# A change to a kernel

A Trainium2 kernel in raw Bass. Each change is traced through the code before it is run; then its result is given, and at the end why.

## The inputs

From the reference program:

~~~python
D_MODEL = 1024
BATCH = 1
SEQ = 256
DEPTH = 2
HEAD_DIM = 64
A_HEADS = D_MODEL // 256
B_HEADS = D_MODEL // 256
C_HEADS = D_MODEL // 128
A_WIDTH = A_HEADS * HEAD_DIM
B_WIDTH = B_HEADS * HEAD_DIM
C_WIDTH = C_HEADS * HEAD_DIM
D_MIX = A_WIDTH + B_WIDTH + C_WIDTH
CHUNK = 128
LN_EPS = 1e-5
RW_DECAY_LORA = 64
RW_A_LORA = 64
RW_GATE_LORA = 128
GN_EPS = 64e-5
C_KV_GROUPS = 2
C_Q_PER_GROUP = C_HEADS // C_KV_GROUPS
C_KV_WIDTH = C_KV_GROUPS * HEAD_DIM
CMP_BLOCK = 32
CMP_STRIDE = 16
CMP_HIDDEN = 2 * HEAD_DIM
SLC_BLOCK = 64
SLC_TOPK = 16
WINDOW = 512
Q_BLOCK = 128
NEG_INF = -1e30
FORCE = 1e4
ROPE_THETA = 500000.0
ROPE_DIM = HEAD_DIM // 4
D_FF = 2816
N_EXPERTS = 8
TOP_K = 2
PLE_DIM = 256
RMS_EPS = 1e-6
N_DENSE = (DEPTH + 1) // 2
N_MOE = DEPTH // 2
A_SIZES = (A_WIDTH, A_WIDTH)
B_SIZES = (B_WIDTH, B_WIDTH, B_WIDTH, RW_DECAY_LORA, RW_A_LORA, RW_GATE_LORA)
C_SIZES = (C_WIDTH,) + (C_KV_WIDTH,) * 6 + (3 * C_HEADS,)
A_COLS = 2 * A_WIDTH
NA_HEADS = 8
def setup_inputs(seed=0):
    out = dict(first_inputs(seed))
    for name, value in second_inputs(seed + 1).items():
        if name != "x":
            out[name + "_2"] = value
    return out
def setup_inputs(seed=0):
    import zlib
    import numpy as np
    out = dict(_drawn_inputs(seed))
    spreads = {}
    factors = {'b_gate_2': 8.0,
     'final_g_2': 7.627,
     'na_rpb_2': 12.928,
     'diff_lambda_2': 5.977,
     'diff_subln_g_2': 4.792,
     'gqa_sink_2': 8.0,
     'router_b': 3.525}
    for name, (base, spread) in spreads.items():
        noise = np.random.default_rng([zlib.crc32(name.encode()), seed]).standard_normal(out[name].shape)
        drawn = base * np.exp(spread * noise) if base else spread * noise
        out[name] = __import__('jax').numpy.asarray(drawn.astype(out[name].dtype))
    for name, factor in factors.items():
        out[name] = (out[name] * factor).astype(out[name].dtype)
    return out
~~~

## The kernel

This version passes the check below. Parts that the changes do not touch are left out, as marked.

~~~python
from contextlib import ExitStack
import math
import numpy as np
import concourse.bass as bass
from concourse import mybir
F32 = mybir.dt.float32
F32R = mybir.dt.float32r
I32 = mybir.dt.int32
ACT = mybir.ActivationFunctionType
ALU = mybir.AluOpType
AX = mybir.AxisListType
P = 128
DM = 1024
SEQ = 256
NBLK = SEQ // P
KT = DM // P
HD = 64
DFF = 2816
FT = DFF // P
CH = FT // 2
NE = 8
# ... lines 22 to 36 left out
SLOTS = 9
SLAB = 2048
# ... lines 39 to 44 left out
        self.sem, self.base, self.step = ctx.enter_context(nc.semaphore(name)), 0, step
# ... lines 46 to 51 left out
        self.counter, self.base, self.names, self.at = counter, counter.base, list(names), 0
# ... lines 53 to 60 left out
    half, exact = 16, 8
# ... lines 62 to 66 left out
def shape_constants():
# ... lines 68 to 77 left out
    lo = np.clip(col - 8, 0, 48)
# ... lines 79 to 99 left out
    c["eye64"] = s == u
    for lev in range(NLEV):
        b = 1 << lev
# ... lines 103 to 109 stand in the diff
CONST_AT = {}
for _name, _v in sorted(shape_constants().items(), key=lambda item: item[0] not in KEPT):
    CONST_AT[_name] = (sum(w for _, _, w in CONST_AT.values()), _v.shape[0], _v.shape[1])
CONST_W = sum(w for _, _, w in CONST_AT.values())
KEPT_W = sum(CONST_AT[_name][2] for _name in KEPT)
class WeightRing:
# ... lines 116 to 123 left out
    def slab(self, n, inner):
        rows = SLAB // inner
# ... lines 126 to 133 left out
    def stream(self, sp, name, used, stop=None):
        first, last = self.range[name]
# ... lines 136 to 147 left out
class Core:
    def __init__(self, nc, ctx, arg):
# ... lines 150 to 159 left out
        self.psum = ctx.enter_context(nc.psum_tensor("psum", [P, 8 * 512], F32))
        self.bank = [self.psum[:, 512 * i:512 * (i + 1)] for i in range(8)]
        sig = lambda name, step=1: Signal(nc, ctx, name, step)
# ... lines 163 to 170 left out
        self.split_hi, self.split_lo, self.hid_high = sig("split_hi"), sig("split_lo"), sig("hid_high")
# ... lines 172 to 178 left out
        self.moe = MoeSignals(nc, ctx)
# ... lines 180 to 184 left out
    def sb(self, name, shape, dt=F32):
        return self.ctx.enter_context(self.nc.sbuf_tensor(name, shape, dt))
    def tmp(self, ctx, name, shape, dt=F32):
        self.count += 1
        return ctx.enter_context(self.nc.sbuf_tensor(f"{name}_{self.count}", shape, dt))
    def c(self, name):
        at, rows, width = CONST_AT[name]
        if at < KEPT_W:
            return self.const[0:rows, at:at + width]
        return self.const1[0:rows, at - KEPT_W:at - KEPT_W + width]
def as_f(ap):
    return ap.bitcast(F32)
def add_square(K, blk, part, n_parts, out):
    width = DM // n_parts
    K.n_sums = n_parts
# ... lines 200 to 204 left out
    K.left_square = (blk, part, n_parts)
# ... lines 206 to 217 left out
    at = 0
    for n, rows in table:
# ... lines 220 to 247 left out
    return np.concatenate([parts[name] for name, _ in PARAMS], axis=1)
def row_to_all(t, offset, n, parts=P):
    return bass.AP(tensor=t.tensor, offset=offset, ap=[[0, parts], [1, n]])
# ... lines 251 to 292 left out
class NormTurn:
    def __init__(self, K, ctx, gain_at, cols, banks, parts=None):
        self.K, self.banks, self.parts, self.n_sums = K, banks, parts, K.n_sums
# ... lines 296 to 299 left out
        at = SEQ if self.banks[kt] in self.banks[0:kt] else 0
        return self.K.bank[self.banks[kt]][:, at:at + SEQ]
    def sum(self, v):
        K = self.K
        K.nc.vector.tensor_reduce(self.stat[:, 0, :], K.sums[:, :, 0:self.n_sums], AX.X, ALU.add).then_inc(K.norm_summed.sem, 1)
    def root(self, a):
        K = self.K
# ... lines 307 to 310 left out
        K = self.K
        v.wait_ge(*K.norm_root(1))
        link(v, K.dve_chain, K.nc.vector.reciprocal(self.stat[:, 2, :], self.stat[:, 1, :]))
        for blk in range(NBLK):
            K.nc.vector.tensor_scalar(self.diag[:, blk, :], K.c("ident"), self.stat[:, 2, blk:blk + 1], None,
                                      ALU.mult).then_inc(K.norm_diag.sem, 1)
    def turn(self, t, kt):
        K = self.K
# ... lines 319 to 321 left out
        for blk in range(NBLK):
# ... lines 323 to 327 left out
    def high(self, a, kt):
        K = self.K
# ... lines 330 to 332 left out
        K = self.K
# ... lines 334 to 339 left out
        K = self.K
# ... lines 341 to 343 left out
        for blk in range(NBLK):
            last = K.nc.tensor.transpose(self.out(kt)[:, blk * P:(blk + 1) * P], K.h[:, blk, kt * P:(kt + 1) * P], K.c("ident"))
        last.then_inc(K.norm_turned.sem, 1)
    def done_raw(self):
        K = self.K
# ... lines 349 to 351 left out
        K = self.K
# ... lines 353 to 366 left out
class SplitSlabs:
    def __init__(self, K, ctx, name, used, slots=2, widths=None, tiles=None, places=None):
        self.K, self.used, self.widths, self.tiles = K, used, widths or {}, tiles or {}
        first, until = K.weights.range[name]
        self.places = [first + n for n in places or range(until - first)]
        self.count, self.slots = len(self.places), slots
        self.parts = [K.tmp(ctx, n, [P, slots, SLAB], F32R) for n in ("slab_high", "slab_low")]
        self.hi, self.lo = K.split_hi.base, K.split_lo.base
# ... lines 375 to 377 left out
    def raw(self, n):
        width, tiles = self.widths.get(n, 256), self.tiles.get(n, KT)
        return self.K.weights.slab(self.places[n], width)[:, 0:tiles, :]
    def pieces(self, t, n):
        return [t[:, k:k + 2, :] for k in range(0, KT, 2)] if n == 0 else [t]
    def high(self, a, n):
# ... lines 384 to 397 left out
        for k, (out, raw) in enumerate(zip(self.pieces(self.of(self.parts[0], 0), 0), self.pieces(self.raw(0), 0))):
# ... lines 399 to 403 left out
        for k, (out, raw, hi) in enumerate(pieces):
# ... lines 405 to 423 left out
def dense_ffn_stage(K, name, weight, factor, gain_at, cols, at_sync=lambda sp: None, leave=False):
# ... lines 425 to 427 left out
    up, silu, hid, down = K.up_done, K.silu_done, K.hidden_done, K.down_done
# ... lines 429 to 440 left out
        gate, gate_sum, lift = (K.tmp(ctx, n, [P, 3, SEQ]) for n in ("gate_act", "gate_sum", "lift"))
        hidden = K.tmp(ctx, "hidden", [P, 3, SEQ])
        hid_hi = K.tmp(ctx, "hid_hi", [P, 3, SEQ], F32R)
        hid_lo = K.tmp(ctx, "hid_lo", [P, 3, SEQ], F32R)
        high = K.tmp(ctx, "weight_high", [P, 2, 3, KT * P], F32R)
        low = K.tmp(ctx, "weight_low", [P, 2, 3, KT * P], F32R)
# ... lines 447 to 543 left out
                    nc.tensor.wait_ge(*act_done("rows"))
# ... lines 545 to 683 left out
        sb = lambda name, shape, dt=F32: ctx.enter_context(K.nc.sbuf_tensor(name, shape, dt))
        self.params = sb("layer_params", [P, PARAMS_W])
        at, view = 0, {}
# ... lines 687 to 701 left out
        self.table = sb("bias_table", [32, 12])
        self.bias_rows = sb("bias_rows", [12, 512])
    def new_mixer(self, K, ctx):
        sb = lambda name, shape: K.tmp(ctx, name, shape)
# ... lines 706 to 726 left out
    hi, mid = 6.28125, float(np.float32(two_pi - 6.28125))
    low = two_pi - hi - mid
# ... lines 729 to 733 left out
        L = lambda ins: link(v, K.dve_chain, ins)
# ... lines 735 to 738 left out
        for part in (hi, mid, low):
# ... lines 740 to 784 left out
        sb = lambda n, shape: K.tmp(ctx, n, shape)
# ... lines 786 to 789 left out
        S = SplitSlabs(K, ctx, name, used=lambda n: made(DENSE_JOBS[n]), widths={11: 24}, places=[place_of(n) for n in range(12)])
# ... lines 791 to 808 left out
        sig, run, a_rate = (NL[:, n, :, :] for n in range(3))
# ... lines 810 to 812 left out
        low, gate_in = low_gate[0:HD, 0:SEQ], low_gate[:, SEQ:2 * SEQ]
# ... lines 814 to 826 left out
        ident = lambda par: K.c("ident")[quad(par), quad(par)]
# ... lines 828 to 830 left out
        bank = K.bank
# ... lines 832 to 840 left out
        dve = Steps(K.dve_step, ["low", "gate", "squares", "run", "run_prev", "clamped", "v", "inputs", ("mask", 0), "AkT",
                                 ("X", 1, 0), ("X", 1, 1), ("X", 2, 0), ("X", 2, 1), "gm_var", ("X", 3, 0), ("X", 3, 1), "RbT",
                                 "v_normed", ("X", 4, 0), ("X", 4, 1), "RkT", ("X", 5, 0), ("X", 5, 1), ("X", 6, 0), ("X", 6, 1)]
                    + [(n, c) for c in chunks for n in ("rhs", "S") if (n, c) != ("S", NRC - 1)] + ["gn_var"])
# ... lines 845 to 986 left out
                        last = nc.tensor.transpose(out[:, b * 24:(b + 1) * 24], gateT[:, b * P:(b + 1) * P], K.c("ident")[0:24, 0:24])
# ... lines 988 to 1262 left out
                    nc.vector.tensor_tensor(old, old, bank[2 + h][:, at * SEQ:512], ALU.subtract).then_inc(*dve.mark(("X", i + 1, h)))
# ... lines 1264 to 1436 left out
    for kt in range(4):
# ... lines 1438 to 1445 left out
def nsa_stage(K, T, layer, leave):
# ... lines 1447 to 1458 left out
    half = lambda t, j: t[j * HD:(j + 1) * HD]
# ... lines 1460 to 1462 left out
    with ctx:
        sb = lambda nm, shape: K.tmp(ctx, nm, shape)
# ... lines 1465 to 1467 left out
        hid = T.cmp_hidden
# ... lines 1469 to 1492 left out
        def gate_of(u):
# ... lines 1494 to 1685 left out
class MoeSignals:
    def __init__(self, nc, ctx):
        sig = lambda name, step=1: Signal(nc, ctx, name, step)
# ... lines 1689 to 1694 stand in the diff
        self.silu, self.hid, self.turned = sig("moe_silu"), sig("moe_hidden"), sig("moe_turned")
        self.hid_high, self.hid_low = sig("moe_hid_high"), sig("moe_hid_low")
# ... lines 1697 to 1702 stand in the diff
    with ctx:
        rows = K.tmp(ctx, "hn_rows", [P, NBLK, DM])
        def first_loads(sp):
            for c in range(3):
                for k, w in enumerate(("moe_w1", "moe_w3", "moe_w2")):
                    sp.dma_start(K.ring_buf[:, 3 * c + k, :], arg[w][c]).then_inc(K.moe.slab[3 * c + k].sem, 16)
        slot_of = K.tmp(ctx, "slot_of", [P, NBLK, 2 * NE])
        gate_of = K.tmp(ctx, "gate_of", [P, NBLK, 2 * NE])
        table = K.tmp(ctx, "item_table", [1, 32], I32)
        place, backT = K.tmp(ctx, "place", [P, NBLK, P]), K.tmp(ctx, "backT", [P, NBLK, P])
        def gather(kts):
            for kt in kts:
                for blk in range(NBLK):
                    last = nc.tensor.matmul(K.bank[5 + kt // 4][:, (kt % 4) * P:(kt % 4 + 1) * P],
# ... lines 1717 to 1724 stand in the diff
    with ctx:
        sb = lambda name, shape: K.tmp(ctx, name, shape)
        be = [P, NBLK, NE]
        stat, gain_rows = sb("stat", [P, 3, NBLK]), sb("ffn_gain_rows", [P, DM])
        hT, router = sb("hT", [P, NBLK, KT, P]), sb("scaled_router", [P, KT, NE])
# ... lines 1730 to 1737 stand in the diff
        dve = Steps(K.dve_step, ["sums", "router", ("copied", 1), ("copied", 3), "rows", "gap", "chosen"])
        wide = lambda s: s.unsqueeze(2).broadcast_to(be)
        rank = K.c("rank").rearrange("p (b e) -> p b e", e=NE)
        turned = lambda b: hT[:, b // 2, 4 * (b % 2):4 * (b % 2) + 4, :].rearrange("p a b -> p (a b)")
        by_expert, sums_at = K.bank[4], K.bank[7]
        gain = vec_at(VEC1, "g_ffn", layer)
        with nc.Block() as block:
# ... lines 1745 to 1753 left out
                        last = nc.tensor.transpose(K.bank[b][:, j * P:(j + 1) * P], K.h[:, b // 2, kt * P:(kt + 1) * P], K.c("ident"))
# ... lines 1755 to 1773 left out
            def _(s):
# ... lines 1775 to 1777 left out
                for b in (0, 2):
                    s.wait_ge(*pe(("turned", b)))
                    nc.scalar.activation(turned(b), K.bank[b][:, :], ACT.Copy).then_inc(*act.mark(("copied", b)))
# ... lines 1781 to 1784 left out
            def _(v):
                L = lambda ins: link(v, K.dve_chain, ins)
                tt = lambda out, x, y, op: L(nc.vector.tensor_tensor(out, x, y, op))
                nc.vector.tensor_reduce(stat[:, 1, :], K.sums[:, :, 0:K.n_sums], AX.X, ALU.add).then_inc(*dve.mark("sums"))
# ... lines 1789 to 1795 stand in the diff
                for b in (1, 3):
                    v.wait_ge(*pe(("turned", b)))
                    nc.vector.tensor_copy(turned(b), K.bank[b][:, :]).then_inc(*dve.mark(("copied", b)))
# ... lines 1799 to 1826 left out
                pair = lambda at: sums_at[:, at * NE:(at + 2) * NE].rearrange("p (b e) -> p b e", e=NE)
                tt(first[:, :, :], pair(0), a, ALU.subtract)
                tt(first[:, :, :], pair(2), first[:, :, :], ALU.add)
                L(nc.vector.scalar_tensor_tensor(first[:, :, :], first[:, :, :], 1000.0, a, ALU.add, ALU.mult))
                for half in range(2):
                    L(nc.vector.tensor_scalar(slot_of[:, :, half * NE:(half + 1) * NE], first[:, :, :], 1000.0 + P * half, None, ALU.subtract))
                    if half == 0:
# ... lines 1834 to 1858 stand in the diff
    UP_A, UP_B, W2 = range(3)
    HALF = SLAB // 2
    LAST = CH - 1
    names = ("moe_w1", "moe_w3", "moe_w2")
    ctx = ExitStack()
    with ctx:
        sb = lambda name, shape, dt=F32: K.tmp(ctx, name, shape, dt)
        weighed = sb("weighed", [P, NBLK, P])
        x_parts = [sb(n, [P, KT, P], F32R) for n in ("expert_x_high", "expert_x_low")]
        w_parts = [sb(n, [P, 3, SLAB], F32R) for n in ("expert_w_high", "expert_w_low")]
# ... lines 1869 to 1875 stand in the diff
        BACK, ADD_BANKS = K.bank[7], (5, 6, 7, 5)
        with nc.Block() as block:
            @block.sync
            def _(sp):
# ... lines 1880 to 1884 left out
                items = sp.value_load(count_at, min_val=NE, max_val=MAX_ITEMS)
# ... lines 1886 to 1896 left out
                for c in range(CH - 3, CH):
                    for k in range(3):
                        sp.wait_ge(low[k].sem, items * 2 * CH + 2 * (c + 1))
# ... lines 1900 to 1903 left out
                W.stop_at = None
            @block.tensor
            def _(t):
# ... lines 1907 to 1913 stand in the diff
                        t.wait_ge(low[k].sem, i * 2 * CH + (2 * (CH + c) + half + 1))
                        hi, lo = (part(n, k, half).rearrange("p (a b) -> p a b", b=512) for n in range(2))
                        for j in range(2):
                            kt = 4 * k + 2 * half + j
                            for m, (x, w) in enumerate(((0, hi), (0, lo), (1, hi))):
                                last = nc.tensor.matmul(out, x_parts[x][:, kt, :], w[:, j, :], start=(kt == 0 and m == 0),
                                                        stop=(kt == KT - 1 and m == 2))
                        last.then_inc(used[k].sem, 1)
# ... lines 1922 to 1924 left out
                        last = nc.tensor.transpose(K.bank[4][:, j * P:(j + 1) * P], hidden[:, j * P:(j + 1) * P], K.c("ident"))
                    last.then_inc(M.turned.sem, 1)
                def down(c, i):
# ... lines 1928 to 1930 left out
                    for j in range(2):
# ... lines 1932 to 1937 left out
                        last.then_inc(used[W2].sem, 1)
                def scatter(i):
                    t.wait_ge(M.y_out.sem, i + 1)
                    t.wait_ge(M.back_out.sem, i + 1)
                    for n in range(4):
                        blk, half = divmod(n, 2)
                        if n == 3:
# ... lines 1945 to 1954 stand in the diff
                            turn(c - 1, i)
# ... lines 1956 to 1973 stand in the diff
                def hi(c, k, half, i):
                    if half == 0:
                        a.wait_ge(M.slab[slot(c, k)].sem, i * (16 * LOADS[c % 3]) + 16 * (c // 3 + 1))
                    a.wait_ge(used[k].sem, i * 2 * CH + (2 * c + half + 1))
                    nc.scalar.activation(part(0, k, half), raw(c, k, half), ACT.Copy).then_inc(high[k].sem, 1)
                def x_high(half, i):
                    a.wait_ge(M.gathered.sem, i * 2 + (half + 1))
                    nc.scalar.activation(x_parts[0][:, 4 * half:4 * half + 4, :].rearrange("p a b -> p (a b)"),
                                         K.bank[5 + half][:, :], ACT.Copy).then_inc(M.x_high.sem, 1)
# ... lines 1983 to 1997 stand in the diff
                        if c < LAST:
                            hi(c + 1, UP_A, 0, i)
                        if c:
                            turned(c - 1, i)
# ... lines 2002 to 2004 left out
                        a.wait_ge(used[UP_B].sem, i * 2 * CH + (2 * c + 4))
                        nc.scalar.activation(gate[:, c % 2, :], K.bank[2 + c % 2][:, 0:256], ACT.Silu).then_inc(M.silu.sem, 1)
                        if c < LAST:
                            hi(c + 1, UP_B, 1, i)
                        if c:
# ... lines 2010 to 2019 stand in the diff
                for n in range(4):
                    a.wait_ge(M.added.sem, items * 4 + (n + 1))
                    add_square(K, n // 2, n % 2, 2, K.bank[n][:, :])
            @block.vector
            def _(v):
                def lo(c, k, half, i):
                    v.wait_ge(high[k].sem, i * 2 * CH + (2 * c + half + 1))
                    nc.vector.tensor_tensor(part(1, k, half), raw(c, k, half), as_f(part(0, k, half)),
                                            ALU.subtract).then_inc(low[k].sem, 1)
                def put_in_place(i):
                    j = v.value_load(table[0:1, bass.ds(i + MAX_ITEMS, 1)], min_val=0, max_val=2 * NE - 1)
# ... lines 2031 to 2040 stand in the diff
                    xs = [x[:, 4 * half:4 * half + 4, :].rearrange("p a b -> p (a b)") for x in x_parts]
                    v.wait_ge(M.x_high.sem, i * 2 + (half + 1))
                    nc.vector.tensor_tensor(xs[1], K.bank[5 + half][:, :], as_f(xs[0]), ALU.subtract).then_inc(M.x_low.sem, 1)
                def turned(c, i):
                    v.wait_ge(M.hid_high.sem, i * CH + (c + 1))
                    nc.vector.tensor_tensor(hid_parts[1][:, :], K.bank[4][:, 0:256], as_f(hid_parts[0][:, :]),
                                            ALU.subtract).then_inc(M.hid_low.sem, 1)
                def add(i):
                    for n in range(4):
                        blk, half = divmod(n, 2)
# ... lines 2051 to 2058 stand in the diff
                    for k in (UP_B, W2):
                        for half in range(2):
                            lo(0, k, half, i)
                    for c in range(CH):
# ... lines 2063 to 2069 left out
                        v.wait_ge(M.silu.sem, i * CH + (c + 1))
                        nc.vector.tensor_tensor(hidden[:, :], gate[:, c % 2, :], K.bank[2 + c % 2][:, 256:512],
                                                ALU.mult).then_inc(M.hid.sem, 1)
                        if c < LAST:
                            lo(c + 1, UP_B, 1, i)
                        if c:
                            for half in range(2):
                                lo(c, W2, half, i)
# ... lines 2078 to 2086 stand in the diff
    first, _ = W.range[name]
    n_slabs = DM // 256
    proj_bank = (4, 5, 0, 1)
    parts = [(0, (0, 1), 6), (1, (0, 1), 7), (2, (0, 1), 2), (3, (0,), 3), (3, (1,), 4)]
    count, every = len(parts), range(len(parts))
    ctx = ExitStack()
    with ctx:
        hn = hn_parts(K, ctx)
        norm = NormTurn(K, ctx, vec_at(VEC1, "g_ple", layer), K.cols1, (0, 1, 2, 3, 0, 1, 2, 3), hn)
        S = SplitSlabs(K, ctx, name, used=lambda n: pe(("gate", n)))
        S.count = n_slabs
        gate = K.tmp(ctx, "ple_gate", [P, DM // 256, NBLK * SEQ])
# ... lines 2099 to 2101 left out
        act = Steps(K.act_step, [("gate", i) for i in every])
        dve = Steps(K.dve_step, [("mixed", i) for i in every])
        rows = lambda b: slice(b * SEQ, (b + 1) * SEQ)
# ... lines 2105 to 2197 left out
        sb = lambda name, shape, dt=F32: K.tmp(ctx, name, shape, dt)
# ... lines 2199 to 2209 left out
    return bass.AP(tensor=arg["skew_scratch"].tensor, offset=head * 512 + P - 1, ap=[[12 * 512 - 1, P], [512, n], [1, T5W]])
# ... lines 2211 to 2215 left out
    for half in range(2):
# ... lines 2217 to 2231 left out
PIECE_AT = [sum(PIECES_OF[:i]) for i in range(len(MIXER_JOBS) + 1)]
PIECE_OWNER = [i for i, n in enumerate(PIECES_OF) for _ in range(n)]
PIECE_SLOTS = 6
FIRST_STEP_JOB = 6
N_UNITS = 24
def mixer_stage(K, T, name, layer):
# ... lines 2238 to 2249 left out
    at = lambda blk: slice(blk * P, (blk + 1) * P)
# ... lines 2251 to 2255 left out
    with ctx:
# ... lines 2257 to 2259 left out
        high, low = (sb(n, [P, PIECE_SLOTS, SLAB // 2], F32R) for n in ("slab_high", "slab_low"))
        gate, half_bias = sb("branch_gate", [P, 3, 2, SEQ]), sb("half_bias", [P, 24])
# ... lines 2262 to 2296 left out
        def weights_at(i, kt):
            q = PIECE_AT[i] + kt // 4
            hi, lo = high_piece(q), low_piece(q)
            return [t[:, (kt % 4) * 256:(kt % 4 + 1) * 256] for t in (hi, lo)]
        def score_of(u, j):
            kind, blk, p = kind_of(u), blk_of(u), pair_of(u)
# ... lines 2303 to 2305 left out
        def bias_of(u):
            kind, blk, p = kind_of(u), blk_of(u), pair_of(u)
# ... lines 2308 to 2312 left out
        def rows_of(u, j, kb):
            kind, p = kind_of(u), pair_of(u)
# ... lines 2315 to 2323 left out
        with nc.Block() as block:
            @block.sync
            def _(sp):
# ... lines 2327 to 2329 left out
                used = lambda n: split_done(PIECE_AT[n + 1] - 1)
# ... lines 2331 to 2338 left out
            def _(t):
# ... lines 2340 to 2350 left out
                def out_product(i, half):
# ... lines 2352 to 2356 left out
                    for blk in blocks:
                        for part in range(2):
                            cols = slice(part * 512, (part + 1) * 512)
                            hi, lo = high_piece(q)[:, cols], low_piece(q)[:, cols]
# ... lines 2361 to 2367 left out
                def dense(i, half):
                    kind, b, n = jobs[i]
# ... lines 2370 to 2931 left out
~~~

## The check

Each version is built for the chip and then run in the instruction-level simulator with its race detector on. The run must end, and the outputs must be finite and agree with the reference within bounds. A version can fail by a data race, a semaphore race, a deadlock, NaN or inf, wrong values, a read of memory that it has not written, or a refusal by the build. The simulator fills memory that was never written with NaN and refuses most reads of bytes that still belong to an earlier tile.

## Change 1, to the kernel above

~~~diff
--- before.py
+++ after.py
@@ -103,7 +103,9 @@
         c[f"level{lev}"] = (s // (2 * b) == u // (2 * b)) & (s // b < u // b)
     c["in_chunk"] = np.broadcast_to(np.arange(SEQ) % RC != 0, (P, SEQ))
     c["slot"] = np.broadcast_to(i[None, :], (P, P))
-    c["item"] = np.repeat(np.arange(NE + 3), NE)[None, :]
+    c["slot_half"] = np.broadcast_to(i[None, :] % (P // 2), (P, P))
+    c["item"] = np.repeat(1 + np.arange(NE + 3), 2 * NE)[None, :]
+    c["candidate"] = np.arange(2 * NE)[None, :]
     c["rank"] = np.broadcast_to(np.tile(8.0 - np.arange(NE), NBLK), (P, NBLK * NE))
     return {name: np.asarray(v, np.float32) for name, v in c.items()}
 KEPT = ("ident", "ones", "na_mask")
@@ -1689,6 +1691,7 @@
         self.slab = [sig(f"expert_slab{s}", 16) for s in range(SLOTS)]
         self.placed, self.weighed, self.gathered = sig("placed"), sig("weighed"), sig("gathered")
         self.x_high, self.x_low = sig("x_high"), sig("x_low")
+        self.sums_out = sig("expert_sums_out")
         self.high = [sig(f"expert_high{k}") for k in range(3)]
         self.low = [sig(f"expert_low{k}") for k in range(3)]
         self.used = [sig(f"expert_used{k}") for k in range(3)]
@@ -1697,6 +1700,8 @@
         self.y_out, self.scattered, self.added = sig("y_out"), sig("scattered"), sig("added")
         self.back_turned, self.back_out = sig("back_turned"), sig("back_out")
 MAX_ITEMS = NE + 3
+FEW = P // 2
+COUNT_AT, TAIL_AT = 2 * MAX_ITEMS, 2 * MAX_ITEMS + 1
 def moe_stage(K, T, layer):
     nc, arg = K.nc, K.arg
     ctx = ExitStack()
@@ -1717,8 +1722,15 @@
                                             rows[:, blk, kt * P:(kt + 1) * P], place[:, blk, :], start=(blk == 0), stop=(blk == 1))
                 if kt % 4 == 3:
                     last.then_inc(K.moe.gathered.sem, 1)
+        def gather_few():
+            for kt in range(KT):
+                for blk in range(NBLK):
+                    last = nc.tensor.matmul(K.bank[5][:, kt * FEW:(kt + 1) * FEW], rows[:, blk, kt * P:(kt + 1) * P],
+                                            place[:, blk, 0:FEW], start=(blk == 0), stop=(blk == 1))
+                if kt % 4 == 3:
+                    last.then_inc(K.moe.gathered.sem, 1)
         moe_route(K, T, layer, rows, slot_of, gate_of, table, place, backT, gather, first_loads)
-        moe_experts(K, slot_of, gate_of, table, place, backT, gather)
+        moe_experts(K, slot_of, gate_of, table, place, backT, gather, gather_few)
 def moe_route(K, T, layer, rows, slot_of, gate_of, table, place, backT, gather, first_loads):
     nc, M = K.nc, K.moe
     ctx = ExitStack()
@@ -1730,8 +1742,11 @@
         lg, first, second, chosen = sb("logits", be), sb("first", be), sb("second", be), sb("chosen", [P, 1 + NBLK, NE])
         a = chosen[:, 1:1 + NBLK, :]
         m = sb("route_max", [P, 4, NBLK])
-        counts = sb("counts", [P, 5, NE])
-        it = sb("items", [1, 3, MAX_ITEMS, NE])
+        both = [1, 2, 2 * NE]
+        tokens, valid = sb("half_tokens", [1, 2 * NE]), sb("half_valid", [1, 2 * NE])
+        kind, kinds_to, at = sb("item_kind", both), sb("kinds_to", both), sb("item_at", both)
+        first_cand, keep, pairs = sb("first_candidate", [1, 2 * NE]), sb("scan_keep", both), sb("pairs", [1, 4])
+        it = sb("items", [1, MAX_ITEMS, 2 * NE])
         num = sb("item_numbers", [1, 32])
         pe = Steps(K.pe_step, [("turned", b) for b in range(4)] + ["logits", "places"])
         act = Steps(K.act_step, ["root", ("copied", 0), ("copied", 2), "exp"])
@@ -1789,7 +1804,12 @@
                 nc.vector.tensor_tensor(router[:, :, :], T.router, K.cols1[:, gain:gain + KT].unsqueeze(2).broadcast_to([P, KT, NE]),
                                         ALU.mult).then_inc(*dve.mark("router"))
                 nc.vector.memset(chosen[:, 0, :], 0.0)
-                nc.vector.memset(counts[:, 3, :], 1.0)
+                nc.vector.memset(valid[:, :], 1.0)
+                nc.vector.memset(first_cand[:, :], 0.0)
+                L(nc.vector.memset(keep[:, :, :], 1.0))
+                nc.vector.memset(valid[:, 0:1], 0.0)
+                nc.vector.memset(first_cand[:, 0:1], 1.0)
+                nc.vector.memset(keep[:, 1, 0:1], 0.0)
                 nc.vector.memset(backT[:, :, :], 0.0).then_inc(M.back_out.sem, 1)
                 v.wait_ge(*act("root"))
                 L(nc.vector.reciprocal(stat[:, 0, :], stat[:, 2, :]))
@@ -1834,25 +1854,37 @@
                         for blk in range(NBLK):
                             last = nc.vector.tensor_scalar(place[:, blk, :], K.c("slot"), slot_of[:, blk, 0:1], None, ALU.is_equal)
                         last.then_inc(M.placed.sem, 1)
-                L(nc.vector.tensor_reduce(counts[:, 4, :], pair(3).rearrange("p b e -> p e b"), AX.X, ALU.add))
-                L(nc.vector.tensor_scalar(counts[:, 0, :], counts[:, 4, :], P + 0.5, 1.0, ALU.is_gt, ALU.add))
-                L(nc.vector.tensor_tensor_scan(counts[:, 1, :], counts[:, 3, :], counts[:, 0, :], 0.0, ALU.mult, ALU.add))
-                tt(counts[:, 2, :], counts[:, 1, :], counts[:, 0, :], ALU.subtract)
-                every = lambda s: s.unsqueeze(1).broadcast_to([1, MAX_ITEMS, NE])
-                item = K.c("item").rearrange("p (i e) -> p i e", e=NE)
-                tt(it[:, 0], item, every(counts[0:1, 1, :]), ALU.is_ge)
-                tt(it[:, 1], item, every(counts[0:1, 1, :]), ALU.is_lt)
-                tt(it[:, 2], item, every(counts[0:1, 2, :]), ALU.is_gt)
-                tt(it[:, 1], it[:, 1], it[:, 2], ALU.mult)
-                L(nc.vector.tensor_reduce(num[:, 0:MAX_ITEMS], it[:, 0], AX.X, ALU.add))
-                L(nc.vector.tensor_reduce(num[:, MAX_ITEMS:2 * MAX_ITEMS], it[:, 1], AX.X, ALU.add))
-                L(nc.vector.scalar_tensor_tensor(num[:, MAX_ITEMS:2 * MAX_ITEMS], num[:, MAX_ITEMS:2 * MAX_ITEMS], float(NE),
-                                                 num[:, 0:MAX_ITEMS], ALU.mult, ALU.add))
-                L(nc.vector.tensor_copy(num[:, 2 * MAX_ITEMS:2 * MAX_ITEMS + 1], counts[0:1, 1, NE - 1:NE]))
-                n = 2 * MAX_ITEMS + 1
-                nc.vector.tensor_copy(table[:, 0:n], num[:, 0:n])
+                few, many = kind[:, 0, :], kind[:, 1, :]
+                L(nc.vector.tensor_reduce(tokens[:, 0:NE], sums_at[0:1, 3 * NE:5 * NE].rearrange("p (b e) -> p e b", e=NE), AX.X, ALU.add))
+                L(nc.vector.tensor_scalar(tokens[:, NE:2 * NE], tokens[:, 0:NE], float(P), None, ALU.subtract))
+                L(nc.vector.tensor_scalar(valid[:, NE:2 * NE], tokens[:, NE:2 * NE], 0.5, None, ALU.is_gt))
+                L(nc.vector.scalar_tensor_tensor(few, tokens[:, :], FEW + 0.5, valid[:, :], ALU.is_lt, ALU.mult))
+                nc.vector.scalar_tensor_tensor(many, tokens[:, :], FEW + 0.5, first_cand[:, :], ALU.is_gt, ALU.max)
+                L(nc.vector.tensor_reduce(pairs[:, 0:1], few, AX.X, ALU.max))
+                L(nc.vector.scalar_tensor_tensor(few[:, NE:NE + 1], pairs[:, 0:1], 0.5, few[:, NE:NE + 1], ALU.is_lt, ALU.max))
+                L(nc.vector.tensor_tensor_scan(kinds_to.rearrange("p a b -> p (a b)"), keep.rearrange("p a b -> p (a b)"),
+                                               kind.rearrange("p a b -> p (a b)"), 0.0, ALU.mult, ALU.add))
+                n_few, n_many = kinds_to[:, 0, 2 * NE - 1:2 * NE], kinds_to[:, 1, 2 * NE - 1:2 * NE]
+                nc.vector.scalar_tensor_tensor(at[:, 0, :], kinds_to[:, 0, :], n_many, kinds_to[:, 0, :], ALU.min, ALU.add)
+                L(nc.vector.tensor_scalar(at[:, 1, :], kinds_to[:, 1, :], 1.0, n_few, ALU.subtract, ALU.min))
+                tt(at[:, 1, :], at[:, 1, :], kinds_to[:, 1, :], ALU.add)
+                tt(at[:, :, :], at[:, :, :], kind[:, :, :], ALU.mult)
+                tt(at[:, 0, :], at[:, 0, :], at[:, 1, :], ALU.add)
+                every = lambda s: s.unsqueeze(1).broadcast_to([1, MAX_ITEMS, 2 * NE])
+                item = K.c("item").rearrange("p (i e) -> p i e", e=2 * NE)
+                tt(it[:, :, :], item, every(at[0:1, 0, :]), ALU.is_equal)
+                tt(it[:, :, :], it[:, :, :], every(K.c("candidate")), ALU.mult)
+                L(nc.vector.tensor_reduce(num[:, MAX_ITEMS:2 * MAX_ITEMS], it[:, :, :], AX.X, ALU.add))
+                L(nc.vector.tensor_scalar(num[:, 0:MAX_ITEMS], num[:, MAX_ITEMS:2 * MAX_ITEMS], NE - 0.5, float(NE), ALU.is_gt, ALU.mult))
+                tt(num[:, 0:MAX_ITEMS], num[:, MAX_ITEMS:2 * MAX_ITEMS], num[:, 0:MAX_ITEMS], ALU.subtract)
+                nc.vector.tensor_tensor(num[:, COUNT_AT:COUNT_AT + 1], n_few, n_many, ALU.add)
+                nc.vector.tensor_tensor(pairs[:, 1:2], n_few, n_many, ALU.is_equal)
+                L(nc.vector.tensor_tensor(pairs[:, 2:3], n_few, n_many, ALU.min))
+                tt(pairs[:, 3:4], pairs[:, 2:3], pairs[:, 1:2], ALU.subtract)
+                tt(num[:, TAIL_AT:TAIL_AT + 1], pairs[:, 3:4], pairs[:, 3:4], ALU.add)
+                nc.vector.tensor_copy(table[:, 0:TAIL_AT + 1], num[:, 0:TAIL_AT + 1])
     K.bias_in.advance(1)
-def moe_experts(K, slot_of, gate_of, table, place, backT, gather):
+def moe_experts(K, slot_of, gate_of, table, place, backT, gather, gather_few):
     nc, arg, W, M = K.nc, K.arg, K.weights, K.moe
     high, low, used = M.high, M.low, M.used
     LOADS = [len(range(g, CH, 3)) for g in range(3)]
@@ -1869,7 +1901,13 @@
         gate, hidden = sb("expert_gate", [P, 2, 256]), sb("expert_hidden", [P, 256])
         hid_parts = [sb(n, [P, 256], F32R) for n in ("expert_hid_high", "expert_hid_low")]
         y = sb("expert_y", [P, DM])
-        count_at = table[0:1, 2 * MAX_ITEMS:2 * MAX_ITEMS + 1]
+        x_few, hid_few = sb("expert_x_few", [P, KT, 2, FEW], F32R), sb("expert_hid_few", [P, 2, 2, FEW], F32R)
+        up_sums = sb("expert_up_sums", [P, 2, 512])
+        fold = K.c("eye64")
+        few_of = lambda t: t.rearrange("p (a b) -> p a b", b=FEW)
+        count_at, tail_at = (table[0:1, n:n + 1] for n in (COUNT_AT, TAIL_AT))
+        def limits(eng):
+            return (eng.value_load(tail_at, min_val=2, max_val=MAX_ITEMS - 1), eng.value_load(count_at, min_val=NE, max_val=MAX_ITEMS))
         slot = lambda c, k: 3 * (c % 3) + k
         raw = lambda c, k, half: K.ring_buf[:, slot(c, k), half * HALF:(half + 1) * HALF]
         part = lambda n, k, half: w_parts[n][:, k, half * HALF:(half + 1) * HALF]
@@ -1907,7 +1945,41 @@
                 for k in range(3):
                     t.sem_inc(used[k].sem, 2)
                     t.sem_inc(low[k].sem, 2 * CH)
-                items = t.value_load(count_at, min_val=NE, max_val=MAX_ITEMS)
+                tail, items = limits(t)
+                def up_few(c, k, i):
+                    out = K.bank[2 + c % 2][:, :]
+                    for half in range(2):
+                        t.wait_ge(low[k].sem, i * 2 * CH + (2 * (CH + c) + half + 1))
+                        both = [part(n, k, half).rearrange("p (a b) -> p a b", b=512) for n in range(2)]
+                        for j in range(2):
+                            kt = 4 * k + 2 * half + j
+                            for n, w in enumerate(both):
+                                last = nc.tensor.matmul(out, x_few[:, kt, :, :], w[:, j, :], start=(kt == 0 and n == 0),
+                                                        stop=(kt == KT - 1 and n == 1))
+                        last.then_inc(used[k].sem, 1)
+                def turn_few(c, pair):
+                    t.wait_ge(M.sums_out.sem, pair * CH + (c + 1))
+                    for b in range(4):
+                        last = nc.tensor.matmul(K.bank[4][:, b * FEW:(b + 1) * FEW], up_sums[:, c % 2, b * P:(b + 1) * P], fold,
+                                                start=True, stop=True)
+                    last.then_inc(M.turned.sem, 1)
+                def down_few(c, i):
+                    t.wait_ge(M.hid_low.sem, i * CH + (c + 1))
+                    if c == 0:
+                        t.wait_ge(M.y_out.sem, i + 1)
+                    t.wait_ge(low[W2].sem, i * 2 * CH + (2 * (CH + c) + 1))
+                    x = hid_few[:, 0, :, :]
+                    for w in range(2):
+                        for n in range(2):
+                            last = nc.tensor.matmul(K.bank[n][:, :], x, part(w, W2, 0)[:, n * 512:(n + 1) * 512],
+                                                    start=(c == 0 and w == 0), stop=False, skip_group_check=True)
+                    last.then_inc(used[W2].sem, 1)
+                    t.wait_ge(M.slab[slot(c, W2)].sem, i * (16 * LOADS[c % 3]) + 16 * (c // 3 + 1))
+                    x = as_f(hid_few[:, 1, :, :])
+                    for n in range(2):
+                        last = nc.tensor.matmul(K.bank[n][:, :], x, raw(c, W2, 1)[:, n * 512:(n + 1) * 512],
+                                                start=False, stop=(c == LAST), skip_group_check=True)
+                        last.then_inc((used, low)[n][W2].sem, 1)
                 def up(c, k, i):
                     out = K.bank[2 + c % 2][:, :]
                     for half in range(2):
@@ -1945,10 +2017,20 @@
                             t.wait_ge(M.added.sem, i * 4 + 1)
                         nc.tensor.matmul(K.bank[ADD_BANKS[n]][:, :], backT[:, blk, :], y[:, half * 512:(half + 1) * 512],
                                          start=True, stop=True).then_inc(M.scattered.sem, 1)
-                gather(range(KT // 2, KT))
-                with t.Fori(0, items) as i:
+                def combine(c, i):
+                    if c == 1:
+                        scatter(i)
+                    if c == 6:
+                        t.wait_ge(M.weighed.sem, i + 1)
+                        t.wait_ge(M.added.sem, i * 4 + 4)
+                        for blk in range(NBLK):
+                            last = nc.tensor.transpose(BACK[:, blk * P:(blk + 1) * P], weighed[:, blk, :], K.c("ident"))
+                        last.then_inc(M.back_turned.sem, 1)
+                def x_ready(i):
                     t.wait_ge(M.x_high.sem, i * 2 + 2)
                     t.wait_ge(M.x_low.sem, i * 2 + 2)
+                def many(i, gather_next):
+                    x_ready(i)
                     for c in range(CH):
                         up(c, UP_A, i)
                         if c:
@@ -1956,18 +2038,32 @@
                         up(c, UP_B, i)
                         if c:
                             down(c - 1, i)
-                        if c == 1:
-                            scatter(i)
-                        if c == 6:
-                            t.wait_ge(M.weighed.sem, i + 1)
-                            t.wait_ge(M.added.sem, i * 4 + 4)
-                            for blk in range(NBLK):
-                                last = nc.tensor.transpose(BACK[:, blk * P:(blk + 1) * P], weighed[:, blk, :], K.c("ident"))
-                            last.then_inc(M.back_turned.sem, 1)
+                        combine(c, i)
                     turn(LAST, i)
                     t.wait_ge(M.placed.sem, i + 2)
-                    gather(range(KT))
+                    gather_next()
                     down(LAST, i)
+                def few(i, pair, gather_next):
+                    x_ready(i)
+                    for c in range(CH):
+                        up_few(c, UP_A, i)
+                        if c:
+                            turn_few(c - 1, pair)
+                        up_few(c, UP_B, i)
+                        if c:
+                            down_few(c - 1, i)
+                        combine(c, i)
+                    turn_few(LAST, pair)
+                    t.wait_ge(M.placed.sem, i + 2)
+                    gather_next()
+                    down_few(LAST, i)
+                gather(range(KT // 2, KT))
+                every = lambda: gather(range(KT))
+                with t.Fori(0, tail // 2) as pair:
+                    many(pair * 2, gather_few)
+                    few(pair * 2 + 1, pair, every)
+                with t.Fori(tail, items) as i:
+                    many(i, every)
                 scatter(items)
             @block.scalar
             def _(a):
@@ -1983,15 +2079,41 @@
                 def turned(c, i):
                     a.wait_ge(M.turned.sem, i * CH + (c + 1))
                     nc.scalar.activation(hid_parts[0][:, :], K.bank[4][:, 0:256], ACT.Copy).then_inc(M.hid_high.sem, 1)
-                items = a.value_load(count_at, min_val=NE, max_val=MAX_ITEMS)
-                with a.Fori(0, items) as i:
+                def hi_w2_few(c, i):
+                    a.wait_ge(M.slab[slot(c, W2)].sem, i * (16 * LOADS[c % 3]) + 16 * (c // 3 + 1))
+                    a.wait_ge(low[W2].sem, i * 2 * CH + 2 * (CH + c))
+                    for n in range(2):
+                        nc.scalar.activation(part(0, W2, 0)[:, n * 512:(n + 1) * 512], raw(c, W2, 0)[:, n * 512:(n + 1) * 512],
+                                             ACT.Copy).then_inc(high[W2].sem, 1)
+                def x_high_few(half, i):
+                    a.wait_ge(M.gathered.sem, i * 2 + (half + 1))
+                    nc.scalar.activation(x_few[:, 4 * half:4 * half + 4, 0, :], few_of(K.bank[5][:, half * 4 * FEW:(half + 1) * 4 * FEW]),
+                                         ACT.Copy).then_inc(M.x_high.sem, 1)
+                def sums_out(c, i):
+                    a.wait_ge(used[UP_B].sem, i * 2 * CH + (2 * c + 4))
+                    a.wait_ge(M.turned.sem, i * CH + (c - 1))
+                    nc.scalar.activation(up_sums[:, c % 2, :], K.bank[2 + c % 2][:, :], ACT.Copy).then_inc(M.sums_out.sem, 1)
+                def silu_few(c, i):
+                    a.wait_ge(M.turned.sem, i * CH + (c + 1))
+                    nc.scalar.activation(gate[:, c % 2, 0:2 * FEW], K.bank[4][:, 0:2 * FEW], ACT.Silu).then_inc(M.silu.sem, 1)
+                def hid_high_few(c, i):
+                    a.wait_ge(M.hid.sem, i * CH + (c + 1))
+                    nc.scalar.activation(hid_few[:, :, 0, :], few_of(hidden[:, 0:2 * FEW]), ACT.Copy).then_inc(M.hid_high.sem, 1)
+                def y_copy():
+                    nc.scalar.activation(y[:, :], K.psum[:, 0:DM], ACT.Copy).then_inc(M.y_out.sem, 1)
+                def back(i):
+                    a.wait_ge(M.back_turned.sem, i + 1)
+                    nc.scalar.activation(backT[:, :, :], BACK[:, 0:2 * P].rearrange("p (b t) -> p b t", t=P),
+                                         ACT.Copy).then_inc(M.back_out.sem, 1)
+                def many(i):
                     for half in range(2):
                         hi(0, UP_A, half, i)
                         x_high(half, i)
                     for half in range(2):
                         hi(0, UP_B, half, i)
                     a.wait_ge(used[W2].sem, i * 2 * CH + 2)
-                    nc.scalar.activation(y[:, :], K.psum[:, 0:DM], ACT.Copy).then_inc(M.y_out.sem, 1)
+                    a.wait_ge(low[W2].sem, i * 2 * CH + 2 * CH)
+                    y_copy()
                     for half in range(2):
                         hi(0, W2, half, i)
                     for c in range(CH):
@@ -2010,10 +2132,42 @@
                             for half in range(2):
                                 hi(c, W2, half, i)
                         if c == 6:
-                            a.wait_ge(M.back_turned.sem, i + 1)
-                            nc.scalar.activation(backT[:, :, :], BACK[:, 0:2 * P].rearrange("p (b t) -> p b t", t=P),
-                                                 ACT.Copy).then_inc(M.back_out.sem, 1)
+                            back(i)
                     turned(LAST, i)
+                def few(i):
+                    for half in range(2):
+                        hi(0, UP_A, half, i)
+                        x_high_few(half, i)
+                    for half in range(2):
+                        hi(0, UP_B, half, i)
+                    a.wait_ge(used[W2].sem, i * 2 * CH + 2)
+                    y_copy()
+                    hi_w2_few(0, i)
+                    for c in range(CH):
+                        if c > 1:
+                            hi_w2_few(c - 1, i)
+                        if c < LAST:
+                            for half in range(2):
+                                hi(c + 1, UP_A, half, i)
+                        if c:
+                            silu_few(c - 1, i)
+                            hid_high_few(c - 1, i)
+                        if c < LAST:
+                            hi(c + 1, UP_B, 0, i)
+                        sums_out(c, i)
+                        if c < LAST:
+                            hi(c + 1, UP_B, 1, i)
+                        if c == 6:
+                            back(i)
+                    hi_w2_few(LAST, i)
+                    silu_few(LAST, i)
+                    hid_high_few(LAST, i)
+                tail, items = limits(a)
+                with a.Fori(0, tail // 2) as pair:
+                    many(pair * 2)
+                    few(pair * 2 + 1)
+                with a.Fori(tail, items) as i:
+                    many(i)
                 a.wait_ge(used[W2].sem, items * 2 * CH + 2)
                 nc.scalar.activation(y[:, :], K.psum[:, 0:DM], ACT.Copy).then_inc(M.y_out.sem, 1)
                 load_sqrt(K)
@@ -2031,10 +2185,10 @@
                     for blk in range(NBLK):
                         last = nc.vector.tensor_scalar(place[:, blk, :], K.c("slot"), slot_of[:, blk, bass.ds(j, 1)], None, ALU.is_equal)
                     last.then_inc(M.placed.sem, 1)
-                def weigh(i):
+                def weigh(i, slots):
                     j = v.value_load(table[0:1, bass.ds(i + MAX_ITEMS, 1)], min_val=0, max_val=2 * NE - 1)
                     for blk in range(NBLK):
-                        last = nc.vector.tensor_scalar(weighed[:, blk, :], K.c("slot"), slot_of[:, blk, bass.ds(j, 1)],
+                        last = nc.vector.tensor_scalar(weighed[:, blk, :], K.c(slots), slot_of[:, blk, bass.ds(j, 1)],
                                                        gate_of[:, blk, bass.ds(j, 1)], ALU.is_equal, ALU.mult)
                     last.then_inc(M.weighed.sem, 1)
                 def x_low(half, i):
@@ -2051,8 +2205,23 @@
                         v.wait_ge(M.scattered.sem, i * 4 + n + 1)
                         to = K.h[:, blk, half * 512:(half + 1) * 512]
                         nc.vector.tensor_tensor(to, to, K.bank[ADD_BANKS[n]][:, :], ALU.add).then_inc(M.added.sem, 1)
-                items = v.value_load(count_at, min_val=NE, max_val=MAX_ITEMS)
-                with v.Fori(0, items) as i:
+                def lo_w2_few(c, i):
+                    v.wait_ge(high[W2].sem, i * 2 * CH + (2 * c + 2))
+                    nc.vector.tensor_tensor(part(1, W2, 0), raw(c, W2, 0), as_f(part(0, W2, 0)), ALU.subtract).then_inc(low[W2].sem, 1)
+                def x_low_few(half, i):
+                    kts = slice(4 * half, 4 * half + 4)
+                    v.wait_ge(M.x_high.sem, i * 2 + (half + 1))
+                    nc.vector.tensor_tensor(x_few[:, kts, 1, :], few_of(K.bank[5][:, half * 4 * FEW:(half + 1) * 4 * FEW]),
+                                            as_f(x_few[:, kts, 0, :]), ALU.subtract).then_inc(M.x_low.sem, 1)
+                def hidden_few(c, i):
+                    v.wait_ge(M.silu.sem, i * CH + (c + 1))
+                    nc.vector.tensor_tensor(hidden[:, 0:2 * FEW], gate[:, c % 2, 0:2 * FEW], K.bank[4][:, 2 * FEW:4 * FEW],
+                                            ALU.mult).then_inc(M.hid.sem, 1)
+                def hid_low_few(c, i):
+                    v.wait_ge(M.hid_high.sem, i * CH + (c + 1))
+                    nc.vector.tensor_tensor(hid_few[:, :, 1, :], few_of(hidden[:, 0:2 * FEW]), as_f(hid_few[:, :, 0, :]),
+                                            ALU.subtract).then_inc(M.hid_low.sem, 1)
+                def many(i):
                     for half in range(2):
                         lo(0, UP_A, half, i)
                         x_low(half, i)
@@ -2078,9 +2247,42 @@
                         if c == 1:
                             add(i)
                         if c == 4:
-                            weigh(i)
+                            weigh(i, "slot")
                             put_in_place(i + 1)
                     turned(LAST, i)
+                def few(i):
+                    for half in range(2):
+                        lo(0, UP_A, half, i)
+                        x_low_few(half, i)
+                    for half in range(2):
+                        lo(0, UP_B, half, i)
+                    lo_w2_few(0, i)
+                    for c in range(CH):
+                        if c > 1:
+                            lo_w2_few(c - 1, i)
+                        if c < LAST:
+                            lo(c + 1, UP_A, 0, i)
+                        if c:
+                            hidden_few(c - 1, i)
+                            hid_low_few(c - 1, i)
+                        if c < LAST:
+                            lo(c + 1, UP_A, 1, i)
+                            for half in range(2):
+                                lo(c + 1, UP_B, half, i)
+                        if c == 1:
+                            add(i)
+                        if c == 4:
+                            weigh(i, "slot_half")
+                            put_in_place(i + 1)
+                    lo_w2_few(LAST, i)
+                    hidden_few(LAST, i)
+                    hid_low_few(LAST, i)
+                tail, items = limits(v)
+                with v.Fori(0, tail // 2) as pair:
+                    many(pair * 2)
+                    few(pair * 2 + 1)
+                with v.Fori(tail, items) as i:
+                    many(i)
                 add(items)
 def ple_stage(K, T, layer, name, at_sync=lambda sp: None):
     nc, W = K.nc, K.weights
~~~

### Trace

1. The diff, in order.
- Constants: `slot_half`, a wider `item`, and `candidate`.
- Semaphore `sums_out`; `FEW`=64, `COUNT_AT`=22, `TAIL_AT`=23.
- `gather_few`: all eight kt products in bank 5, with `gathered` raised twice.
- Routing: few/many candidates, their positions, count and tail in `table`.
- Expert buffers: `x_few`, `hid_few`, `up_sums`, `fold`.
- PE: `up_few`, `turn_few`, `down_few`, `few`, and two loops.
- ACT: `hi_w2_few`, `x_high_few`, `sums_out`, `silu_few`, `hid_high_few`; `many` gains a `low[W2]` wait.
- DVE: `lo_w2_few`, `x_low_few`, `hidden_few`, `hid_low_few`; `weigh` takes a slot table.

2. Does the item order fit the loops? Few number f goes to `f + min(f, n_many)`: 2, 4, 6. Many number m goes to `m + min(m-1, n_few)`: 1, 3, 5. Candidate 0 is forced many by `first_cand` and barred from few by `valid[:, 0:1]`=0. If no few exists, candidate NE is forced; experts 1..7 then hold at least 455 of 512 choices, so expert 0 has at most 57 and that item is empty. `tail` is 2·(min − equal): counts 4 and 4 give 6, and 3 and 5 give 6. It stays in 2..10, and at least one item remains for the second loop, so the last item is many. The indices fit the 32-entry table.

3. Are the routing writes finished before they are read? Instructions without `L`, such as the one for `many`, are followed by linked ones before the scan reads `kind`. `keep[:, 1, 0:1]`=0 restarts the scan for the second row. The order closes.

4. Is the folded arithmetic right? `x_few[:, kt, :, :]` gives 64 high and 64 low columns, so `up_few` leaves both partial sums in rows s and s+64. `turn_few` multiplies by `fold`, which must be [128, 64] with ones at row%64; the rows of `eye64` are in lines left out. Its four outputs fill bank 4 columns 0:256: gate in 0:128, up in 128:256. `silu_few` and `hidden_few` use those ranges. `down_few` leaves high and low rows in banks 0 and 1, and `slot_half` in `weigh` adds both into each token. The values are consistent if `eye64` has that shape.

5. Can two increments meet one wait on `low[W2]`? DVE adds one and PE adds one per c. `hi_w2_few(c)` waits for `2*(CH+c)` past the item's base, so both increments of c-1 must be in. At c=0 the start is 22, at c=5 the wait is 32, at c=10 it is 42. DVE's next increment follows `high[W2]` and hence this wait. `down_few(c)` waits for that value plus one, which only DVE's new increment can supply. No ambiguity appears.

6. Do totals for the next item agree? `used[W2]` gains one from the first half and one from raw product n=0, making 22 per item; `low[W2]` gains 11+11. `high[W2]` gains 22. In `many`, `a.wait_ge(low[W2].sem, i * 2 * CH + 2 * CH)` holds `y_copy` behind product n=1 of a preceding few item. A few item's predecessor is many, so its `used` wait suffices.

7. Are `up_sums`, bank 2/3 and bank 4 reused safely? `sums_out(c)` waits for `turned` at i·11+c−1: 10, 11, 12 for i=1, c=0,1,2, which covers `turn_few(c-2)`. `up_few(c)` comes after `turn_few(c-2)`, which waited for the copy of that bank. `sums_out(c)` follows the wait for `hid(c-1)` on ACT, so `turn_few(c)` cannot overwrite bank 4 before DVE has read it. At c=10 the trailing `hid_low` wait in `down_few(LAST)` protects the next item.

8. Is there a cycle? ACT at c=5 needs `down_few(3)` for `hi_w2_few(4)`; PE issues that at trip 4, after ACT's trip-4 `hid_high_few(3)`. `silu_few(4)` needs `turn_few(4)`, which needs `sums_out(4)` from ACT's trip 4. `hi(6, UP_B, 0)` needs only the first half of `up_few(5, UP_B)`. After the loop, `hi_w2_few(10)` needs `down_few(9)`, issued in PE's trip 10. No ring forms.

9. What orders PE and ACT on bank 5 at the start of a few item? For i=1, `gather_few` writes kt 0..3 to columns 0:256 and raises `gathered` to 3. It carries on at once with kt 4..7, in `K.bank[5][:, kt * FEW:(kt + 1) * FEW]`, columns 256:512. ACT in `x_high_few(0, 1)` waits only for `i * 2 + (half + 1)` = 3 and then reads columns 0:256 of bank 5. The bytes differ, but the bank and all four quadrants are the same. The page "PSUM — Partial Sum Buffer" of the Trainium skill states that a TensorE write and a ScalarE read of one bank and quadrant at once raise a collision even at disjoint columns, and asks for guarding by bank.

10. Does another ACT wait close that? Before the read ACT has only `hi(0, UP_A, 0, 1)`, with the slab and `used[UP_A]` waits; the last `used[UP_A]` increment of item 0 precedes the gather. The `used[W2]` wait that follows the gather comes later, after both x reads. Nothing makes PE wait for `x_high` within `gather_few`. The old `gather` put the second four kt in bank 6, so the same early signal was harmless there.

11. Does the low part add another overlap? `x_low_few(0, 1)` on DVE needs `x_high` ≥ 3 and `gathered` is never waited for by it. It may read bank 5 during the second four products, and also while ACT runs `x_high_few(1, 1)`, since ACT does not wait for `x_low`. The same skill page counts read against read between two engines as a collision. The first few item always exists, so this path is reached on every input.

12. Space grows by 4096+1024+4096 bytes for the new expert tiles and 928 bytes of constants; the total cannot be formed. Operands of `down_few` are F32R pairs or F32 pairs, and outputs stay within one bank.

13. The strongest finding is bank 5: PE's second half of `gather_few` and ACT's first-half read are unordered, with DVE and ACT reads overlapping after it. Counts, tail and folding appear sound. The forecast is a PSUM bank conflict; the remaining doubt is whether disjoint columns in a bank are judged by bank.

Verdict before the run: it fails with a data race (chance of passing: 39 in 100).

### Result

The version failed with a data race.

~~~text
PsumBankConflict: PSUM bank conflict (core 0): Activation READ(psum) and the earlier PE WRITE(psum) both use PSUM bank 5, partitions 0-31, and nothing orders them: the earlier instruction is PE instruction #4369 and engine Activation is only synchronized with PE instructions through #4361.
Prior Instruction I-8454 :  PE Matmult out=[dt.float32@psum_set+3008:[[4096, 128], [1, 64]]] in=[dt.float32@place_103_set+128:[[256, 128], [1, 64]], dt.float32@hn_rows_99_set+1920:[[2048, 128], [1, 128]]] start_tensor_calc=False stop_tensor_calc=True tile_size=(128, 128) tile_position=(0, 0)  update:S[gathered]++1
Current Instruction I-10003 : ACT Activation wait:S[gathered]>=R[Activation_tmp_10000] out=[dt.float32r@expert_x_few_134_set:[[1024, 128], [128, 4], [1, 64]]] in=[dt.float32@psum_set+2560:[[4096, 128], [1, 256]], 0, 1, 0] func=ActivationFunctionType.Copy  update:S[x_high]++1
~~~

## Trying a fix

Step 9 found it: `Activation` instruction I-10003 is `x_high_few` reading columns 0:256 of bank 5, and PE #4369 (I-8454, offset 3008) is a kt 7 product. Step 11's overlap is the same slip. Each four kt need their own bank, as in `gather`.

~~~diff
--- before.py
+++ after.py
@@ -1726,5 +1726,5 @@
             for kt in range(KT):
                 for blk in range(NBLK):
-                    last = nc.tensor.matmul(K.bank[5][:, kt * FEW:(kt + 1) * FEW], rows[:, blk, kt * P:(kt + 1) * P],
+                    last = nc.tensor.matmul(K.bank[5 + kt // 4][:, (kt % 4) * FEW:(kt % 4 + 1) * FEW], rows[:, blk, kt * P:(kt + 1) * P],
                                             place[:, blk, 0:FEW], start=(blk == 0), stop=(blk == 1))
                 if kt % 4 == 3:
@@ -2088,5 +2088,5 @@
                 def x_high_few(half, i):
                     a.wait_ge(M.gathered.sem, i * 2 + (half + 1))
-                    nc.scalar.activation(x_few[:, 4 * half:4 * half + 4, 0, :], few_of(K.bank[5][:, half * 4 * FEW:(half + 1) * 4 * FEW]),
+                    nc.scalar.activation(x_few[:, 4 * half:4 * half + 4, 0, :], few_of(K.bank[5 + half][:, 0:4 * FEW]),
                                          ACT.Copy).then_inc(M.x_high.sem, 1)
                 def sums_out(c, i):
@@ -2212,5 +2212,5 @@
                     kts = slice(4 * half, 4 * half + 4)
                     v.wait_ge(M.x_high.sem, i * 2 + (half + 1))
-                    nc.vector.tensor_tensor(x_few[:, kts, 1, :], few_of(K.bank[5][:, half * 4 * FEW:(half + 1) * 4 * FEW]),
+                    nc.vector.tensor_tensor(x_few[:, kts, 1, :], few_of(K.bank[5 + half][:, 0:4 * FEW]),
                                             as_f(x_few[:, kts, 0, :]), ALU.subtract).then_inc(M.x_low.sem, 1)
                 def hidden_few(c, i):
~~~

PE fills bank 6 while ACT reads bank 5, and DVE reads each bank only after ACT has raised `x_high` for it. Reuse of bank 6 is already ordered: `scatter` follows `x_ready`, and the next gather follows `placed`, which DVE raises after `add`. No count or space total changes. The remaining risk is a fault that the first one hid, such as the left-out shape of `eye64` or the shared count on `low[W2]`. Chance of passing: 77 in 100.

The patched version passed the check.

The pass bears out the bank split: nothing reported after the first try. It was not run on a chip. The patch cures the fault and gives up nothing of the change. "`scatter` follows `x_ready`" is false for the closing `scatter(items)`, but nothing reads the gather just before it. The shape of `eye64` was a named doubt about left-out lines, not part of the cause. The DVE hunk was not run alone.

## Why change 1 failed

The deciding rule, in the message and in the Trainium skill's page "PSUM — Partial Sum Buffer", is that engines are kept apart by bank and quadrant, not by bytes. The old `gather` was protected by its split: `K.bank[5 + kt // 4]` left only bank 6 to be written after its first raise of `gathered`.

A run on a chip can go wrong when the accesses overlap: the page measures error 1004 and mostly wrong data for colliding readers, even at disjoint columns. This kernel on a chip: not run.

The trace in hindsight. The forecast was right, by the real cause. Steps 9 and 10 decided it and hold: the early signal releases ACT, and no earlier ACT wait covers the rest.

The result settles step 13's doubt whether disjoint columns count by bank: they do. Step 4 rested on left-out lines for the rows of `eye64`, step 3 on the unprinted `link`, and step 12 formed no space total; the patched version, which keeps these lines, passes the check with them. Step 11's further overlaps (DVE against PE, DVE against ACT) were not reported; they follow from the code, and the patched version does not have them.

To carry over. When smaller results are packed into one PSUM bank but the producer still signals per part, check whether the first signal releases a reader on another engine while the producer is still writing that bank in the same quadrants; disjoint columns do not separate them.
